# A change to a kernel

A Trainium2 kernel in Tile. Each change is traced through the code before it is run; then its result is given, and at the end why.

## The inputs

From the reference program:

~~~python
D_MODEL = 2048
BATCH = 1
SEQ = 128
DEPTH = 1
DEC_BATCH = 1
DEC_SEQ = 256
PAST_LEN = 128
GRID_W = 64
CHUNK = 128
EPS = 1e-6
M_HEADS = 4
M_DK = 256
M_DV = 256
M_WIDTH = M_HEADS * M_DV
R_HEADS = 8
R_DK = 128
R_DV = 128
R_WIDTH = R_HEADS * R_DV
ROPE_BASE = 10000.0
ROPE_FREQS = R_DK // 4
S_HEADS = 16
S_P = 64
S_GROUPS = 2
S_N = 128
S_WIDTH = S_HEADS * S_P
CONV_W = 4
CONV_CH = S_WIDTH + 2 * S_GROUPS * S_N
D_FF = 4 * D_MODEL
N_BRANCH = 3
IN_SIZES = (M_HEADS * M_DK, M_HEADS * M_DK, M_WIDTH, M_WIDTH, 2 * M_HEADS, 2 * M_HEADS,
            R_HEADS * R_DK, R_HEADS * R_DK, R_WIDTH, R_WIDTH,
            S_WIDTH, CONV_CH, 2 * S_HEADS,
            N_BRANCH * D_MODEL)
IN_COLS = sum(IN_SIZES)
kernel_name = "hybrid_mlstm_retnet_ssd_diffusion_step"
_first_inputs = setup_inputs
_narrow_inputs = setup_inputs
~~~

The reference program's inputs, by name, type and shape:

~~~text
x_prompt: float32 [1, 128, 2048]
x_sample: float32 [1, 256, 2048]
c: float32 [1, 2048]
state_mlstm_C: float32 [1, 1, 2, 4, 256, 256]
state_mlstm_n: float32 [1, 1, 2, 4, 256]
state_mlstm_m: float32 [1, 1, 2, 4]
state_ret: float32 [1, 1, 2, 8, 128, 128]
state_ssd: float32 [1, 1, 2, 16, 64, 128]
c_ctx: float32 [2048]
w_mod: float32 [1, 2048, 12288]
b_mod: float32 [1, 12288]
norm_mix_g: float32 [1, 2048]
norm_mlp_g: float32 [1, 2048]
w_in: float32 [1, 2048, 16944]
m_igate_b: float32 [1, 2, 4]
m_fgate_b: float32 [1, 2, 4]
m_norm_g: float32 [1, 1024]
r_decay: float32 [1, 2, 8]
r_norm_g: float32 [1, 1024]
s_conv_w: float32 [1, 4, 1536]
s_conv_b: float32 [1, 1536]
s_dt_bias: float32 [1, 2, 16]
s_a_log: float32 [1, 2, 16]
s_d: float32 [1, 16]
s_norm_g: float32 [1, 1024]
w_br_m: float32 [1, 1024, 2048]
w_br_r: float32 [1, 1024, 2048]
w_br_s: float32 [1, 1024, 2048]
w_out: float32 [1, 2048, 2048]
w_ff1: float32 [1, 2048, 8192]
w_ff2: float32 [1, 8192, 2048]
final_norm_g: float32 [2048]
~~~

## The kernel

This version passes the check below. Parts that the changes do not touch are left out, as marked.

~~~python
from collections import deque
from contextlib import ExitStack
import concourse.bass as bass
import concourse.tile as tile
from concourse import mybir
from concourse._compat import with_exitstack
F32 = mybir.dt.float32
F32R = mybir.dt.float32r
AF = mybir.ActivationFunctionType
ALU = mybir.AluOpType
PSUM = bass.MemoryType.PSUM
DRAM = bass.MemoryType.DRAM
D = 2048
T = 384
KT = D // 128
DFF = 8192
EPS = 1e-6
MQ, MK, MV, MO, MI = 0, 1024, 2048, 3072, 4096
RQ, RK, RV, RG = 4112, 5136, 6160, 7184
SZ, SX, SDT, GL = 8208, 9232, 10768, 10800
# ... lines 21 to 37 stand in the diff
                norm_mlp_g, w_in, m_igate_b, m_fgate_b, m_norm_g, r_decay, r_norm_g, s_conv_w, s_conv_b,
                s_dt_bias, s_a_log, s_d, s_norm_g, w_br_m, w_br_r, w_br_s, w_out, w_ff1, w_ff2,
# ... lines 40 to 46 stand in the diff
            kw = {"space": space} if space is not None else {"side": side, "reuse_waits": "tile"}
            self.p = self.st.enter_context(tc.tile_pool(name=name, bufs=1, **kw))
        def __call__(self, shape, name, bufs=1, tag=None, dt=F32):
            return self.p.tile(shape, dt, name=name, tag=tag or name, bufs=bufs)
        def close(self):
            self.st.close()
    psum = Pool("psum", space=PSUM)
    dram = Pool("dram", space=DRAM)
    cst = Pool("cst")
    strm = Pool("strm")
    hp = Pool("hp")
    P = {}
    def bank(name="sb"):
# ... lines 60 to 67 stand in the diff
        act.activation(out=out, in_=in_, func=AF.Copy, **kw)
    def tt(eng, out, a, b, op):
        eng.tensor_tensor(out=out, in0=a, in1=b, op=op)
    def bcast(ap, axis, n):
        u = ap.unsqueeze(axis)
        s = list(u.shape)
        s[axis] = n
        return u.to_broadcast(s)
    def mm(out, l, r, start=True, stop=True):
        pe.matmul(out, l, r, start=start, stop=stop)
    def tp(out, in_):
# ... lines 79 to 125 stand in the diff
            b.evac(b.ps)
            b.ps = None
            if b.post:
                b.post()
        pend_evac.clear()
    def later(n, fn):
        delayed.append([n, fn])
    def run_delayed(everything=False):
        cur = delayed[:]
        delayed.clear()
        for e in cur:
            e[0] -= 1
            if e[0] <= 0 or everything:
                e[1]()
            else:
                delayed.append(e)
    def bg_steps(n):
        while n and bg:
# ... lines 144 to 146 left out
            except StopIteration:
                bg.popleft()
    def drain():
# ... lines 150 to 156 stand in the diff
            if k0 == 0 and blk.sync:
                flush_evac()
# ... lines 159 to 165 stand in the diff
                if k0 == 0:
                    blk.ps = [gbank(), gbank()] + ([bank()] if blk.kind == "B5" else [])
                    if blk.kind == "B2":
                        mm(blk.ps[0], zcol, zero, True, False)
                for kk in range(uk):
                    k = k0 + kk
                    ah, al = blk.operand(k)
                    first, last = k == 0, k == blk.kt - 1
# ... lines 174 to 179 left out
                    else:
                        for t_ in range(3):
# ... lines 182 to 184 left out
                            else:
                                o = blk.ps[t_ // 2][:, 256 * (t_ % 2):256 * (t_ % 2) + 256]
                                st = first and t_ == 2
                            mm(o, ah[:, ts_], wh[:, kk], st, False)
# ... lines 189 to 196 stand in the diff
        flush_evac()
    cp = cst([128, CWID], "cp")
    def K(n):
        o, s = CW[n]
        return cp[:, o:o + s]
    ident, ones = K("ident"), K("ones")
    start = Pool("start", "right")
    xt = start([128, 3, D], "xt")
# ... lines 205 to 230 stand in the diff
    lg = cst([128, 16], "lg")
    sdv = cst([128, 16], "sdv")
    pool.memset(biasv, 0.0)
    pool.memset(alog, 0.0)
# ... lines 235 to 249 stand in the diff
    zcol = cs[0:1].bitcast(mybir.dt.bfloat16).rearrange("p k (m e) -> p (k m) e", e=8)[:, :, 4]
    pt = bank()
    tp(pt[:, 0:32], crow)
# ... lines 253 to 258 left out
    gmix, gmlp, b_sh, b_sc = (vec[:, 16 * i:16 * i + 16] for i in range(4))
    dve.tensor_scalar(out=b_sc, in0=b_sc, scalar1=1.0, scalar2=None, op0=ALU.add)
    gm, gr, gs = vec[:, 64:72], vec[:, 72:80], vec[:, 80:88]
# ... lines 262 to 268 stand in the diff
        dve.tensor_copy(out=vec[:, 64:164], in_=p[:, 0:100])
    scr_mod = dram([2, 2, D], "scr_mod")
    macc = cst([128, 2, 512], "macc")
# ... lines 272 to 308 stand in the diff
                dve.tensor_copy(out=shF[:, kk], in_=pv)
            else:
                dve.scalar_tensor_tensor(out=scF[:, kk], in0=pv, scalar=1.0, in1=bcast(gmlp[:, kk], 2, 2),
# ... lines 312 to 322 stand in the diff
    graw = start([128, KT, 48], "graw")
    scr_g = dram([3 * KT, 128, T], "scr_g")
# ... lines 325 to 383 stand in the diff
            t = start([128, T], "ht", bufs=2)
            for v, a, b in GRP:
                if k % 2:
                    act.activation(out=t[:, a:b], in_=p[:, a:b], func=AF.Identity, scale=scA[:, k, v:v + 1],
                                   bias=shA[:, k, v:v + 1])
                else:
                    dve.tensor_scalar(out=t[:, a:b], in0=p[:, a:b], scalar1=scA[:, k, v:v + 1],
# ... lines 391 to 452 stand in the diff
        pool.memset(gl_.bitcast(F32), 0.0)
        gv = graw[:, 8 * hf:8 * hf + 8]
        for lo_, n, w, o in ((0, 4, 4, 0), (16, 2, 16, 16)):
            src = gv[:, :, lo_:lo_ + n * w].rearrange("p k (a b) -> p k a b", a=n)
            dh = gh.rearrange("p k (a b) -> p k a b", b=32)[:, :, 0:n, o:o + w]
# ... lines 458 to 478 stand in the diff
        az = Pm([128, T], "az", bufs=2, tag="W")
        u, zp = (Pm([128, T], n, bufs=2, tag="sg") for n in ("u", "zp"))
        p, s = (Pm([128, T], n, bufs=2, tag="qs") for n in ("p_", "s_"))
        s2 = Pm([128, T], "s2")
        dve.scalar_tensor_tensor(out=az, in0=z, scalar=-1.0, in1=z, op0=ALU.mult, op1=ALU.max)
        dve.tensor_scalar(out=zp, in0=z, scalar1=K("sgn"), scalar2=0.0, op0=ALU.mult, op1=ALU.max)
# ... lines 485 to 501 left out
        act.copy(out=sh, in_=spl[64:128])
        yield
        av = Pm([64, 1], "av")
        mmv, dmv, dmm = K("mm")[0:64], K("dm")[0:64], K("dmm")[0:64]
        dve.scalar_tensor_tensor(out=av, in0=alog, scalar=-1.0, in1=dmv, op0=ALU.mult, op1=ALU.mult)
        y = u[0:64]
        dve.tensor_scalar(out=y, in0=spl[0:64], scalar1=av, scalar2=None, op0=ALU.mult)
# ... lines 509 to 514 stand in the diff
        yT = Pm([128, 192], "yT")
        dve.tensor_copy(out=yT, in_=yp[:, 0:192])
        yield
        cp_ = bank()
        for c_ in range(3):
# ... lines 520 to 522 left out
        act.copy(out=CS, in_=cp_[0:64, 0:T])
        yield
        R1, M = p[0:64], s[0:64]
        dve.tensor_scalar(out=R1, in0=z[0:64], scalar1=mmv, scalar2=None, op0=ALU.mult)
        dve.scalar_tensor_tensor(out=R1, in0=CS, scalar=dmm, in1=R1, op0=ALU.mult, op1=ALU.add)
        for c_ in range(3):
# ... lines 529 to 564 left out
        sp.dma_start(out=scr[0], in_=TT)
        sp.dma_start(out=scr[1], in_=E)
        sp.dma_start(out=scr[2], in_=CS)
        sp.dma_start(out=scr3, in_=e3[:, 0:3])
# ... lines 569 to 579 left out
        for q, src in enumerate((R1, Q2, Q3)):
# ... lines 581 to 589 left out
            else:
                dve.tensor_copy(out=colC, in_=pv)
                for d in range(2):
                    act.activation(out=colC[:, :, 32 * d:32 * d + 16], in_=colC[:, :, 32 * d:32 * d + 16], func=AF.Exp)
        yield
        tt(dve, wdt, colB, colC, ALU.mult)
# ... lines 596 to 602 stand in the diff
            t = Pm([128, 2, T], "qT", bufs=2)
            for i in range(2):
                act.copy(out=t[:, i], in_=ps[i][:, 0:T])
            heads[h] = {"q": t}
        return f
    def m_evac_k(h):
        def f(ps):
            t = Pm([128, 2, T], "kT", bufs=2)
            for i in range(2):
                dve.tensor_scalar(out=t[:, i], in0=ps[i][:, 0:T], scalar1=0.0625, scalar2=None, op0=ALU.mult)
            heads[h]["k"] = t
        return f
    def m_evac_v(h):
        def f(ps):
            t = Pm([128, 3, 258], "v1", bufs=2)
            pool.memset(t[:, :, 256:258], 1.0)
            act.copy(out=t[:, 0:2, 0:256], in_=r3(ps[0], 2))
            dve.tensor_copy(out=t[:, 2, 0:256], in_=ps[1][:, 0:256])
            heads[h]["v"] = t
            bg.append(m_scan(h))
        return f
    def m_scan(h):
# ... lines 625 to 637 left out
        for c_ in range(3):
# ... lines 639 to 642 left out
        act.copy(out=ktok[:, 2], in_=b1[:, 0:256])
        yield
        sT = bank()
        for c_ in range(3):
# ... lines 647 to 691 left out
        sq = Pm([128, 4], "sq", bufs=2)
        for c_ in range(3):
# ... lines 694 to 703 left out
            for d in range(2):
# ... lines 705 to 712 left out
                else:
                    dve.scalar_tensor_tensor(out=hb[:, c_], in0=p_[:, 0:256], scalar=r, in1=hb[:, c_],
                                             op0=ALU.mult, op1=ALU.add)
# ... lines 716 to 722 stand in the diff
        for t in range(2):
            p_ = bank()
# ... lines 725 to 729 left out
    def m_evac_o(h):
        def f(ps):
            for i in range(2):
                sg = Pm([128, T], "sg", bufs=2)
# ... lines 734 to 744 stand in the diff
    def m_end():
        p_ = bank()
        tp(p_[0:16, 0:128], nTt)
# ... lines 748 to 759 left out
    for h in range(4):
        strip(W, MO + 256 * h, KT, h_op, m_evac_o(h), pre=drain if h == 3 else None, post=m_end if h == 3 else None)
# ... lines 762 to 860 left out
        for c_ in range(3):
# ... lines 862 to 867 left out
        p_ = bank()
        cb = bank()
        for c_ in range(3):
# ... lines 871 to 922 left out
        def f(ps):
            Ps, y_s = P["s"], P["y_s"]
            if j == 0:
                SS["sqs"] = Ps([128, T], "sqs", tag="xc")
            sqs = SS["sqs"]
            for i in range(2):
                ct = 2 * j + i
                sz = Ps([128, T], "sz", bufs=2, tag="xp")
                act.activation(out=sz, in_=ps[i][:, 0:T], func=AF.Silu)
                tt(pool, y_s[:, ct], y_s[:, ct], sz, ALU.mult)
                s2 = Ps([128, T], "s2_", bufs=2, tag="ac")
                act.activation(out=sqs if ct == 0 else s2, in_=y_s[:, ct], func=AF.Square)
                if ct:
                    tt(pool, sqs, sqs, s2, ALU.add)
                pool.tensor_scalar(out=y_s[:, ct], in0=y_s[:, ct], scalar1=gs[:, ct:ct + 1], scalar2=None, op0=ALU.mult)
        return f
    def s_end():
        p_ = bank()
        mm(p_[:, 0:T], ones, SS["sqs"])
        run_delayed(True)
# ... lines 943 to 955 stand in the diff
        strip(W, SX + 256 * j, KT, h_op, s_conv(j))
    ahead = set((1, j) for j in range(8))
    def gate_ahead(b, j, pool_, tag):
        def f(ps):
            for i in range(2):
                sg = P[pool_]([128, T], "ga_", bufs=2, tag=tag)
                act.activation(out=sg, in_=ps[i][:, 0:T], func=AF.Sigmoid)
# ... lines 963 to 968 stand in the diff
        strip(W, SZ + 256 * j, KT, h_op, s_evac_z(j), pre=drain if j == 3 else None, post=(lambda: bg.append(s_end())) if j == 3 else None)
    RR = {}
    def r_begin():
# ... lines 972 to 975 left out
        for d in range(2):
            act.activation(out=RR["wk"][:, 8 * d:8 * d + 8], in_=lg[:, 8 * d:8 * d + 8], func=AF.Exp,
                           scale=K("wkp")[:, d:d + 1])
# ... lines 979 to 981 left out
    def r_evac_qk(p, which):
        def f(ps):
            Pr = P["r"]
            t = Pr([128, 3, 256], which + "tok", bufs=2)
            src = r_tok(ps)
            act.activation(out=t[:, 0], in_=src[0], func=AF.Copy, scale=1.0 if which == "q" else 128.0 ** -0.5)
            for c_ in (1, 2):
                cos, sin = (K(n + which)[:, 64 * c_ - 64:64 * c_] for n in ("cos", "sin"))
                t1, t2 = Pr([128, 4, 64], "rt1"), Pr([128, 4, 64], "rt2")
# ... lines 991 to 1000 left out
        def f(ps):
            t = P["r"]([128, 3, 256], "vtok", bufs=2)
            src = r_tok(ps)
            for c_ in range(3):
                act.copy(out=t[:, c_], in_=src[c_])
            heads[p]["v"] = t
            bg.append(r_scan(p))
        return f
    def r_scan(p):
        Pr = P["r"]
        Hd = heads.pop(p)
        qt, kt, v = Hd["q"], Hd["k"], Hd["v"]
# ... lines 1013 to 1018 left out
        for hh in range(2):
# ... lines 1020 to 1073 left out
            act.copy(out=o[:, hh], in_=op[:, 0:T])
            yield
            jk = Pr([128, T], "jk", tag="sg", bufs=2)
# ... lines 1077 to 1083 stand in the diff
        yield
# ... lines 1085 to 1098 left out
        def f(ps):
            for i in range(2):
                sg = P["r"]([128, T], "sg", bufs=2)
                act.activation(out=sg, in_=ps[i][:, 0:T], func=AF.Silu)
                tt(pool, sg, sg, RR[2 * p + i], ALU.mult)
                y_split(2 * p + i, sg)
        return f
    def r_end():
        run_delayed(True)
        P["r"].close()
        P["g"] = Pool("pg", "right")
# ... lines 1110 to 1115 stand in the diff
        strip(W, RV + 256 * p, KT, h_op, r_evac_v(p), "B2")
    for p in range(4):
        strip(W, RG + 256 * p, KT, h_op, r_evac_g(p), pre=drain if p == 3 else None, post=r_end if p == 3 else None)
# ... lines 1119 to 1121 left out
    seq = [(1, j) for j in range(8)] + [(0, j) for j in (4, 5, 6, 7, 0, 1, 2, 3)] + [(2, j) for j in range(8)]
# ... lines 1123 to 1129 left out
        def f(ps):
            sg = GG[n] = P["g"]([128, 2, T], "sg", bufs=3)
            for i in range(2):
                act.activation(out=sg[:, i], in_=ps[i][:, 0:T], func=AF.Sigmoid)
        return f
    def b_evac(n):
        def f(ps):
            b, j = seq[n]
            mg, sg = P["mg"], GG.pop(n)
            for i in range(2):
                k = 2 * j + i
                if b == 2:
                    tt(pool, sg[:, i], sg[:, i], P["Rs"], ALU.mult)
                if b == 1:
                    tt(dve, mg[:, k], ps[i][:, 0:T], sg[:, i], ALU.mult)
                else:
                    tt(dve, sg[:, i], ps[i][:, 0:T], sg[:, i], ALU.mult)
                    tt(pool, mg[:, k], mg[:, k], sg[:, i], ALU.add)
            g_load(n + 2)
# ... lines 1149 to 1169 left out
    def merged_end():
        mg_split(14)
        mg_split(15)
        P["g"].close()
# ... lines 1174 to 1185 stand in the diff
        for i in range(3):
            sp.dma_start(out=x2[:, i], in_=xsrc[i])
        P["o"] = Pool("po", "right")
# ... lines 1189 to 1198 left out
        def f(ps):
            x2, ga = P["x2"], P["ga"]
            q = slice(512 * n, 512 * n + 512)
            if n == 3:
                act.activation(out=P["r2"], in_=P["r2"], func=AF.Sqrt)
            for i in range(3):
                t = P["o"]([128, 512], "to", bufs=3)
                tt(dve, t, ps[i], ga[:, min(i, 1), q], ALU.mult)
                tt(dve if n == 3 else pool, x2[:, i, q], x2[:, i, q], t, ALU.add)
                act.activation(out=t, in_=x2[:, i, q], func=AF.Square, accum_out=P["sso"][:, i, n:n + 1])
            if n < 3:
                bg.append(x2_turn(n))
        return f
    def turn(k):
        p_ = bank()
# ... lines 1214 to 1217 left out
    def x2_turn(n):
        for k in range(4 * n, 4 * n + 4):
            yield
            turn(k)
    def norm2():
# ... lines 1223 to 1229 stand in the diff
            dve.tensor_scalar(out=dg[:, i], in0=ident, scalar1=r[:, i:i + 1], scalar2=None, op0=ALU.mult)
        for k in (12, 13):
            turn(k)
        p_ = bank()
# ... lines 1234 to 1238 left out
        hi = P["h2i"] = P["h2"]([128, KT, T], "h2i", dt=F32R)
        lo = P["h2l"] = P["h2"]([128, KT, T], "h2l", dt=F32R)
# ... lines 1241 to 1248 left out
                turn(14 + k)
# ... lines 1250 to 1257 stand in the diff
        P["rf"] = P["f"]([128, 3], "rf")
# ... lines 1259 to 1264 stand in the diff
        return P["ahi"][:, k], P["alo"][:, k]
    def f1_evac(j):
# ... lines 1267 to 1273 stand in the diff
                tt(dve, P["alo"][:, k], t, P["ahi"][:, k].bitcast(F32), ALU.subtract)
        return f
    def f2_evac(fc, n):
        def f(ps):
            x2 = P["x2"]
            q = slice(512 * n, 512 * n + 512)
# ... lines 1280 to 1286 stand in the diff
                    act.activation(out=t, in_=x2[:, i, q], func=AF.Square, accum_out=P["ssf"][:, i, n:n + 1])
                    if n < 3:
                        tt(pool, x2[:, i, q], x2[:, i, q], P["fg"][:, q], ALU.mult)
        return f
    def h2_end():
        P["h2"].close()
# ... lines 1293 to 1308 stand in the diff
        if i == 1:
            rnd(x2[:, i, 0:1536], x2[:, i, 0:1536], scale=r[:, i:i + 1])
# ... lines 1311 to 1335 left out
    cp = np.zeros((128, CWID), f)
# ... lines 1337 to 1351 left out
    pos = np.arange(256)
# ... lines 1353 to 1368 left out
def kernel(**inputs):
# ... lines 1370 to 1376 left out
    for name in ["cpack"] + _INS:
        a = _constants() if name == "cpack" else _np.ascontiguousarray(inputs[name])
        arrays[f"in_{name}_dram"] = a
        args.append(nc.dram_tensor(f"in_{name}_dram", a.shape, _mybir.dt.from_np(a.dtype), kind="ExternalInput").ap())
    for i, (shape, dtype) in enumerate(_OUTS):
        dt = _mybir.dt.from_np(_np.dtype(dtype))
        args.append(nc.dram_tensor(f"out_{i}_dram", shape, dt, kind="ExternalOutput").ap())
# ... lines 1384 to 1388 left out
~~~

## The check

Each version is built for the chip and then run in the instruction-level simulator with its race detector on. The run must end, and the outputs must be finite and agree with the reference within bounds. A version can fail by a data race, a semaphore race, a deadlock, NaN or inf, wrong values, a read of memory that it has not written, or a refusal by the build. The simulator fills memory that was never written with NaN and refuses most reads of bytes that still belong to an earlier tile. Tile gives a tile its slot at its first write; tiles of one tag take their slots in the order in which the code first writes them, while other ready work may be reordered; a deadlock over slots is found when the kernel is built. The race detector takes semaphore waits and drains, with what follows from them, as order. Queue order serves between TensorE's matmuls and transposes, except in the row-tile case below; on another engine it does not order a compute instruction's write after an earlier compute instruction's read, whatever the distance. It also counts as data races, when nothing orders them, two engines on one PSUM bank and 32-partition quadrant, reads included; two matmuls from different row tiles of one tiling mode into one bank and quadrant; and two Pool instructions in which different Q7 cores both read or both write the same 16 partitions, the cores being counted from each operand's start partition. A wait on an engine's compute instruction covers its earlier compute instructions. Most reads of SBUF or PSUM bytes last written under another tensor's name are refused, padding included.

## Change 1, to the kernel above

~~~diff
--- before.py
+++ after.py
@@ -21,17 +21,16 @@
 GRP = ((0, 0, 128), (1, 128, 384))
 CW = {}
 CWID = 0
-for _n, _s in (("ident", 128), ("triU", 128), ("triL", 128), ("relF", 128), ("relB", 128),
-               ("bigF", 128), ("bigB", 128), ("pqF", 128), ("pqB", 128),
-               ("cosq", 128), ("sinq", 128), ("cosk", 128), ("sink", 128), ("ones", 128),
-               ("wkp", 2), ("sel2", 2), ("mm", 1), ("dm", 1), ("dmm", 1), ("sgn", 1), ("eps", 1)):
+for _n, _s in (("ident", 128), ("wkp", 2), ("sel2", 2), ("mm", 1), ("dm", 1), ("dmm", 1), ("sgn", 1), ("eps", 2),
+               ("triU", 128), ("triL", 128), ("relF", 128), ("relB", 128), ("bigF", 128), ("bigB", 128),
+               ("pqF", 128), ("pqB", 128), ("cosq", 128), ("sinq", 128), ("cosk", 128), ("sink", 128), ("ones", 128)):
     CW[_n] = (CWID, _s)
     CWID += _s
-CWID += CWID % 2
+CW0 = CW["triU"][0]
 class Block:
     def __init__(self, kind, operand, evac, kt, post=None, pre=None, sync=False):
         self.kind, self.operand, self.evac, self.kt = kind, operand, evac, kt
-        self.post, self.pre, self.sync, self.ps = post, pre, sync, None
+        self.post, self.pre, self.sync, self.ps, self.pops = post, pre, sync, None, 0
 @with_exitstack
 def hybrid_step(ctx: ExitStack, tc: tile.TileContext, cpack, x_prompt, x_sample, c, state_mlstm_C,
                 state_mlstm_n, state_mlstm_m, state_ret, state_ssd, c_ctx, w_mod, b_mod, norm_mix_g,
@@ -40,7 +39,7 @@
                 final_norm_g, y_prompt, y_sample, new_C, new_n, new_m, new_ret, new_ssd):
     nc = tc.nc
     act, dve, pool, pe, sp = nc.scalar, nc.vector, nc.gpsimd, nc.tensor, nc.sync
-    RAWB, SPB = 3, 3
+    RAWB, SPB = 6, 3
     class Pool:
         def __init__(self, name, side="left", space=None):
             self.st = ExitStack()
@@ -60,8 +59,8 @@
         return psum([128, 512], name, bufs=3, tag="s")
     def gbank(name="gb"):
         return psum([128, 512], name, bufs=4, tag="g")
-    def raw_tile(name="raw"):
-        return strm([128, 2048], name, bufs=RAWB, tag="raw")
+    def raw_tile():
+        return strm([128, 1024], "raw", bufs=RAWB)
     def r3(ap, a):
         return ap.rearrange("p (a b) -> p a b", a=a)
     def rnd(out, in_, **kw):
@@ -79,47 +78,53 @@
         n = in_.shape[0]
         pe.transpose(out, in_, ident[0:n, 0:n])
     raw_list, unit_list = [], []
-    raws, splits = {}, {}
+    raws, splits, done = {}, {}, set()
     pos = {"raw": 0, "split": 0, "used": 0}
     pend_evac, bg, delayed = [], deque(), []
-    tune = {"bg": 1, "mods": False, "due": 0}
+    tune = {"bg": 1, "rate": 0.0, "due": 0.0, "pops": 3}
     mods = deque()
     def strip(w, c0, kt, operand, evac, kind="A", row0=0, post=None, pre=None, sync=False):
-        nk, ncol, uk = (4, 512, 2) if kind == "B5" else (8, 256, 4)
+        uk, ncol = (2, 512) if kind == "B5" else (4, 256)
         blk = Block(kind, operand, evac, kt, post, pre, sync)
-        for r in range(kt // nk):
-            a = row0 + r * nk * 128
-            src = w[a:a + nk * 128, c0:c0 + ncol].rearrange("(k p) f -> p k f", p=128)
-            raw_list.append((src, nk))
-            for u in range(nk // uk):
-                unit_list.append((blk, len(raw_list) - 1, u, r * nk + u * uk, uk))
-            tune["due"] += nk // uk
-            if mods and tune["mods"] and tune["due"] >= 4:
-                tune["due"] = 0
+        blk.pops = tune["pops"]
+        for k0 in range(0, kt, uk):
+            a = row0 + k0 * 128
+            raw_list.append((w[a:a + uk * 128, c0:c0 + ncol].rearrange("(k p) f -> p k f", p=128), uk))
+            unit_list.append((blk, len(raw_list) - 1, k0, uk))
+            tune["due"] += tune["rate"]
+            if mods and tune["due"] >= 1:
                 m = mods.popleft()
-                raw_list.append((mod_src(*m), 4))
-                unit_list.append((Block("M", m, None, KT), len(raw_list) - 1, 0, 0, 1))
-    def emit_raws(n=None):
-        while pos["raw"] < (len(raw_list) if n is None else n) and (n or pos["raw"] - pos["used"] < RAWB):
+                tune["due"] -= 3 if m[2] == 7 else 1
+                raw_list.append((mod_src(*m), 2))
+                unit_list.append((Block("M", m, None, KT), len(raw_list) - 1, 0, 1))
+    def raw_done(i):
+        done.add(i)
+        while pos["used"] in done:
+            done.discard(pos["used"])
+            pos["used"] += 1
+    def emit_raws():
+        while pos["raw"] < min(len(raw_list), pos["used"] + RAWB):
             src, nk = raw_list[pos["raw"]]
             t = raw_tile()
-            sp.dma_start(out=r3(t, nk) if nk else t, in_=src)
+            sp.dma_start(out=r3(t, nk), in_=src)
             raws[pos["raw"]] = t
             pos["raw"] += 1
     def emit_splits(n):
         while pos["split"] < min(n, len(unit_list)):
             i = pos["split"]
-            blk, ri, u, k0, uk = unit_list[i]
-            emit_raws(ri + 1)
+            blk, ri, k0, uk = unit_list[i]
+            emit_raws()
+            while ri not in raws:
+                pop_mods(1)
+                emit_raws()
             if blk.kind != "M":
-                s = raws[ri][:, 1024 * u:1024 * u + 1024]
+                s = raws.pop(ri)
                 hi = strm([128, 1024], "whi", bufs=SPB, dt=F32R)
                 lo = strm([128, 1024], "wlo", bufs=SPB, dt=F32R)
                 rnd(hi, s)
                 tt(dve, lo, s, hi.bitcast(F32), ALU.subtract)
                 splits[i] = (r3(hi, uk), r3(lo, uk))
-                if u == 1:
-                    pos["used"] += 1
+                raw_done(ri)
             pos["split"] += 1
     def flush_evac():
         for b in pend_evac:
@@ -150,7 +155,7 @@
         while bg:
             bg_steps(1)
     def run_units():
-        for i, (blk, ri, u, k0, uk) in enumerate(unit_list):
+        for i, (blk, ri, k0, uk) in enumerate(unit_list):
             emit_splits(i + SPB)
             emit_raws()
             run_delayed()
@@ -159,7 +164,7 @@
             if k0 == 0 and blk.pre:
                 blk.pre()
             if blk.kind == "M":
-                mod_tile(*blk.operand, raws.pop(ri))
+                mod_tile(*blk.operand, raws.pop(ri), ri)
                 continue
             else:
                 wh, wl = splits.pop(i)
@@ -189,8 +194,7 @@
                             mm(o, ah[:, ts_], wl[:, kk], False, False)
                             mm(o, al[:, ts_], wh[:, kk], False, last and (t_ > 0 or blk.kind == "B5"))
             bg_steps(tune["bg"])
-            for _ in range(min(3, len(dq))):
-                dq.popleft()()
+            pop_mods(blk.pops)
             flush_evac()
             if k0 + uk == blk.kt:
                 pend_evac.append(blk)
@@ -205,26 +209,15 @@
     xsrc = [x_prompt[0], x_sample[0, 0:128], x_sample[0, 128:256]]
     crow = start([32, 128], "crow")
     vr1 = start([64, 128], "vr1")
-    vr2 = start([84, 128], "vr2")
-    vr3 = start([16, 128], "vr3")
     def rows(v):
         return v.rearrange("(a b) -> a b", b=128)
     sp.dma_start(out=crow[0:16], in_=rows(c_ctx))
     sp.dma_start(out=crow[16:32], in_=rows(c[0]))
-    sp.dma_start(out=cp, in_=cpack)
+    sp.dma_start(out=cp[:, 0:CW0], in_=cpack[:, 0:CW0])
     for i in range(3):
         sp.dma_start(out=xt[:, i], in_=xsrc[i])
     for o, v in ((0, norm_mix_g[0]), (16, norm_mlp_g[0]), (32, b_mod[0, 0:D]), (48, b_mod[0, D:2 * D])):
         sp.dma_start(out=vr1[o:o + 16], in_=rows(v))
-    def load_vectors():
-        for o, n, v in ((0, 8, m_norm_g[0]), (8, 8, r_norm_g[0]), (16, 8, s_norm_g[0]), (72, 12, s_conv_b[0])):
-            sp.dma_start(out=vr2[o:o + n], in_=rows(v))
-        for w in range(4):
-            sp.dma_start(out=vr2[24 + 12 * w:36 + 12 * w], in_=rows(s_conv_w[0, w]))
-        for d in range(2):
-            for h in range(4):
-                o = d * 8 + h * 2
-                sp.dma_start(out=vr3[o:o + 2], in_=rows(state_mlstm_n[0, 0, d, h]))
     biasv = cst([128, 1], "biasv")
     alog = cst([64, 1], "alog")
     m0 = cst([64, 1], "m0")
@@ -235,15 +228,9 @@
     pool.memset(m0, 0.0)
     def colv(v):
         return v.rearrange("(a b) -> a b", b=1)
-    def load_small():
-        for d in range(2):
-            sp.dma_start(out=biasv[32 * d:32 * d + 4], in_=colv(m_igate_b[0, d]))
-            sp.dma_start(out=biasv[64 + 32 * d:68 + 32 * d], in_=colv(m_fgate_b[0, d]))
-            sp.dma_start(out=biasv[32 * d + 16:32 * d + 32], in_=colv(s_dt_bias[0, d]))
-            sp.dma_start(out=alog[32 * d + 16:32 * d + 32], in_=colv(s_a_log[0, d]))
-            sp.dma_start(out=m0[32 * d:32 * d + 4], in_=colv(state_mlstm_m[0, 0, d]))
-            sp.dma_start(out=lg[:, 8 * d:8 * d + 8], in_=r_decay[0, d].partition_broadcast(128))
-        sp.dma_start(out=sdv, in_=s_d[0].partition_broadcast(128))
+    later_loads = deque()
+    def load_later(dst, src):
+        later_loads.append(lambda: sp.dma_start(out=dst, in_=src))
     cs = cst([128, KT, 32], "cs")
     pool.memset(cs, 0.0)
     zero = cs[0:1].bitcast(mybir.dt.bfloat16)[:, :, 32:64]
@@ -262,7 +249,7 @@
     convw = vec[:, 88:136].rearrange("p (w t) -> p w t", w=4)
     convb = vec[:, 136:148]
     n0T = vec[:, 148:164]
-    def take_vectors():
+    def take_vectors(vr2, vr3):
         p = bank()
         tp(p[:, 0:84], vr2)
         tp(p[:, 84:100], vr3)
@@ -272,37 +259,32 @@
     dq = deque()
     def mod_src(m, q, r):
         o = m * D + 512 * q
-        return w_mod[0, 512 * r:512 * r + 512, o:o + 512].rearrange("(k p) f -> p k f", p=128)
-    def mod_tile(m, q, r, t):
-        t = r3(t, 4)
-        if r == 0:
-            bm = mod_tile.bm = cst([64, 512], "bm")
-            o = m * D + 512 * q
-            sp.dma_start(out=bm[0:1], in_=b_mod[0:1, o:o + 512])
+        return w_mod[0, 256 * r:256 * r + 256, o:o + 512].rearrange("(k p) f -> p k f", p=128)
+    def mod_init(m, q):
+        o = m * D + 512 * q
+        for v in range(2):
+            sp.dma_start(out=macc[0:1, v], in_=b_mod[0:1, o:o + 512])
+    def mod_begin():
+        if quarters:
+            m, q = quarters.popleft()
+            dq.extendleft((None, lambda: mod_init(m, q), None, lambda: pool.memset(macc, 0.0), None, None))
+    def mod_tile(m, q, r, t, ri):
+        t = r3(t, 2)
         def op(kk, v):
-            k = 4 * r + kk
-            if k == 0:
-                dve.tensor_scalar(out=macc[:, v], in0=t[:, kk], scalar1=cs[:, k, v:v + 1], scalar2=None, op0=ALU.mult)
-            else:
-                dve.scalar_tensor_tensor(out=macc[:, v], in0=t[:, kk], scalar=cs[:, k, v:v + 1], in1=macc[:, v],
-                                         op0=ALU.mult, op1=ALU.add)
-        def done():
-            pos["used"] += 1
-            if r == 3:
-                dq.append(lambda: mod_end(m, q, mod_tile.bm))
-        for kk in range(4):
-            for v in range(2):
-                dq.append(lambda kk=kk, v=v: op(kk, v))
-        dq.append(done)
-    def mod_end(m, q, bm):
+            dve.scalar_tensor_tensor(out=macc[:, v], in0=t[:, kk], scalar=cs[:, 2 * r + kk, v:v + 1], in1=macc[:, v],
+                                     op0=ALU.mult, op1=ALU.add)
+        def last():
+            op(1, 1)
+            raw_done(ri)
+        dq.extend((lambda: op(0, 0), lambda: op(0, 1), lambda: op(1, 0), last))
+        if r == 7:
+            dq.extend((None, lambda: mod_end(m, q)))
+    def mod_end(m, q):
         p = bank()
         if m in (3, 4):
             for j in range(4):
                 for v in range(2):
-                    o = p[:, 2 * j + v:2 * j + v + 1]
-                    f = slice(128 * j, 128 * j + 128)
-                    mm(o, macc[:, v, f], ones[:, 0:1], True, False)
-                    mm(o, bm[0:1, f], ones[0:1, 0:1], False, True)
+                    mm(p[:, 2 * j + v:2 * j + v + 1], macc[:, v, 128 * j:128 * j + 128], ones[:, 0:1])
             kk = slice(4 * q, 4 * q + 4)
             pv = r3(p[:, 0:8], 4)
             if m == 3:
@@ -312,11 +294,20 @@
                                          op0=ALU.add, op1=ALU.mult)
         else:
             for v in range(2):
-                mm(p[32 * v:32 * v + 32], ones[:, 0:32], macc[:, v], True, False)
-                mm(p[32 * v:32 * v + 32], ones[0:1, 0:32], bm[0:1], False, True)
-            act.copy(out=bm, in_=p[0:64])
+                mm(p[32 * v:32 * v + 32], ones[:, 0:32], macc[:, v])
+            row = macc[0:64, 0]
+            act.copy(out=row, in_=p[0:64])
             for v in range(2):
-                sp.dma_start(out=scr_mod[0 if m == 2 else 1, v:v + 1, 512 * q:512 * q + 512], in_=bm[32 * v:32 * v + 1])
+                later(1, lambda v=v: sp.dma_start(out=scr_mod[0 if m == 2 else 1, v:v + 1, 512 * q:512 * q + 512],
+                                                  in_=row[32 * v:32 * v + 1]))
+        mod_begin()
+    def pop_mods(n):
+        while n and dq:
+            f = dq.popleft()
+            if f is None:
+                break
+            f()
+            n -= 1
     ss = start([128, 3], "ss")
     rst = start([128, 3], "rst")
     acc = start([128, KT, T], "acc")
@@ -325,59 +316,72 @@
     junk = acc.rearrange("p k t -> p (k t)")
     for i in range(3):
         act.activation(out=junk[:, D * i:D * i + D], in_=xt[:, i], func=AF.Square, accum_out=ss[:, i:i + 1])
-    act.activation(out=rst, in_=ss, func=AF.Sqrt, scale=1.0 / D, bias=K("eps"))
+    act.activation(out=rst, in_=ss, func=AF.Sqrt, scale=1.0 / D, bias=K("eps")[:, 0:1])
     dve.reciprocal(out=rst, in_=rst)
     scA, shA, scF, shF = (cst([128, KT, 2], n) for n in ("scA", "shA", "scF", "shF"))
     hhi = hp([128, KT, T], "hhi", dt=F32R)
     hlo = hp([128, KT, T], "hlo", dt=F32R)
-    NG = 8
-    mraw, wraw, wsp, mps = {}, {}, {}, {}
-    def st_mod_load(i, m):
-        for hf in range(2):
-            t = start([128, 8, 256], "mraw", bufs=3)
-            o = m * D + 256 * i
-            sp.dma_start(out=t, in_=w_mod[0, 1024 * hf:1024 * hf + 1024, o:o + 256].rearrange("(k p) f -> p k f", p=128))
-            mraw[i, m, hf] = t
-    def st_w_load(i, hf):
-        t = raw_tile()
-        o = GL + D + 1024 * hf
-        sp.dma_start(out=r3(t, 2), in_=w_in[0, 256 * i:256 * i + 256, o:o + 1024].rearrange("(k p) f -> p k f", p=128))
-        wraw[i, hf] = t
-    def st_load(i):
-        if i < NG:
-            st_mod_load(i, 1)
-            st_w_load(i, 0)
-            st_mod_load(i, 0)
-            st_w_load(i, 1)
-    def st_gemv(i, m):
-        if i >= NG:
+    groups = [(k, 1) for k in range(4)] + [(k, 2) for k in range(4, KT, 2)]
+    NG = len(groups)
+    todo, mraw, wraw, wsp, mps = deque(), {}, {}, {}, {}
+    held = {"m": 0, "w": 0}
+    units = [(g, u) for g in range(NG) for u in range(2 * groups[g][1])]
+    for g, (k0, n) in enumerate(groups):
+        seq = [("m", (g, m, hf), w_mod[0, 1024 * hf:1024 * hf + D // n, m * D + 128 * k0:m * D + 128 * k0 + 128 * n], KT // n)
+               for m in (1, 0) for hf in range(n)]
+        ws = [("w", (g, u), w_in[0, 128 * k0:128 * k0 + 128 * n, GL + D + 1024 // n * u:GL + D + 1024 // n * u + 1024 // n], n)
+              for u in range(2 * n)]
+        todo.extend(seq + ws if n == 1 else seq[0:2] + ws[0:2] + seq[2:4] + ws[2:4])
+    def st_pump():
+        while todo and held[todo[0][0]] < (4 if todo[0][0] == "m" else RAWB):
+            kind, key, src, nk = todo.popleft()
+            held[kind] += 1
+            t = start([128, 2048], "mraw", bufs=4) if kind == "m" else raw_tile()
+            sp.dma_start(out=r3(t, nk), in_=src.rearrange("(k p) f -> p k f", p=128))
+            (mraw if kind == "m" else wraw)[key] = r3(t, nk)
+    def st_scale(g):
+        k0, n = groups[g]
+        xi = xt[:, :, 128 * k0:128 * k0 + 128 * n]
+        tt(pool, xi, xi, bcast(rst, 2, 128 * n), ALU.mult)
+    def st_gemv(g, m):
+        if g >= NG:
             return
+        n = groups[g][1]
         if m == 1:
-            mps[i] = bank("gemv")
-            xi = xt[:, :, 256 * i:256 * i + 256]
-            tt(pool, xi, xi, bcast(rst, 2, 256), ALU.mult)
-        o = 0 if m else 256
-        for hf in range(2):
-            t = mraw.pop((i, m, hf))
-            for kk in range(8):
-                k, g = 8 * hf + kk, kk % 4
-                mm(mps[i][32 * g:32 * g + 32, o:o + 256], cs[:, k], t[:, kk], k < 4, k >= 12)
+            mps[g] = bank("gemv")
+        o = 0 if m else 128 * n
+        for hf in range(n):
+            t = mraw.pop((g, m, hf))
+            nk = KT // n
+            for kk in range(nk):
+                k = nk * hf + kk
+                q = k % 4
+                mm(mps[g][32 * q:32 * q + 32, o:o + 128 * n], cs[:, k], t[:, kk], k < 4, k >= 12)
+            held["m"] -= 1
         if m == 0:
-            r = macc[:, i % 2]
-            act.copy(out=r, in_=mps.pop(i))
-            mps[i] = r
-    def st_build(i):
-        if i >= NG:
+            p = mps.pop(g)
+            mps[g] = macc[:, g % 2, 0:256 * n]
+            act.copy(out=mps[g], in_=p[:, 0:256 * n])
+            if g + 1 < NG:
+                st_scale(g + 1)
+        st_pump()
+    def st_vec(g):
+        if g >= NG:
             return
-        r = mps.pop(i)
+        k0, n = groups[g]
+        r = mps.pop(g)
         p = bank()
-        for j in range(4):
+        for j in range(2 * n):
             mm(p[:, 2 * j:2 * j + 2], r[:, 128 * j:128 * j + 128], K("sel2"))
-        kk = slice(2 * i, 2 * i + 2)
-        tt(dve, scA[:, kk], r3(p[:, 0:4], 2), bcast(b_sc[:, kk], 2, 2), ALU.add)
+        kk = slice(k0, k0 + n)
+        tt(dve, scA[:, kk], r3(p[:, 0:2 * n], n), bcast(b_sc[:, kk], 2, 2), ALU.add)
         tt(dve, scA[:, kk], scA[:, kk], bcast(gmix[:, kk], 2, 2), ALU.mult)
-        tt(dve, shA[:, kk], r3(p[:, 4:8], 2), bcast(b_sh[:, kk], 2, 2), ALU.add)
-        for k in (2 * i, 2 * i + 1):
+        tt(dve, shA[:, kk], r3(p[:, 2 * n:4 * n], n), bcast(b_sh[:, kk], 2, 2), ALU.add)
+    def st_build(g):
+        if g >= NG:
+            return
+        k0, n = groups[g]
+        for k in range(k0, k0 + n):
             p = bank()
             for c_ in range(3):
                 tp(p[:, 128 * c_:128 * c_ + 128], xt[:, c_, 128 * k:128 * k + 128])
@@ -391,62 +395,48 @@
                                       scalar2=shA[:, k, v:v + 1], op0=ALU.mult, op1=ALU.add)
             rnd(hhi[:, k], t)
             tt(dve, hlo[:, k], t, hhi[:, k].bitcast(F32), ALU.subtract)
-    def st_split(n):
-        i, u = divmod(n, 4)
-        if i >= NG:
+    def st_split(i):
+        if i >= len(units):
             return
-        s_ = r3(wraw[i, u // 2], 2)[:, :, 512 * (u % 2):512 * (u % 2) + 512]
-        hi = strm([128, 2, 512], "whi", bufs=SPB, dt=F32R)
-        lo = strm([128, 2, 512], "wlo", bufs=SPB, dt=F32R)
+        g, u = units[i]
+        n = groups[g][1]
+        w = 1024 // n
+        s_ = wraw.pop((g, u))
+        hi = strm([128, n, w], "whi", bufs=SPB, dt=F32R)
+        lo = strm([128, n, w], "wlo", bufs=SPB, dt=F32R)
         rnd(hi, s_)
         tt(dve, lo, s_, hi.bitcast(F32), ALU.subtract)
-        wsp[n] = (hi, lo)
-    def st_unit(n):
-        i, u = divmod(n, 4)
-        st_split(n + 2)
-        wh, wl = wsp.pop(n)
-        for c_ in range(4):
+        wsp[i] = (hi, lo)
+        held["w"] -= 1
+        st_pump()
+    def st_half(i, half):
+        g, u = units[i]
+        k0, n = groups[g]
+        if half:
+            st_split(i + 2)
+        wh, wl = wsp[i]
+        nc_ = 8 // n
+        for c_ in range(nc_ // 2 * half, nc_ // 2 * half + nc_ // 2):
             p = gbank()[:, 0:T]
             q = slice(128 * c_, 128 * c_ + 128)
-            for kk in range(2):
-                k = 2 * i + kk
+            for kk in range(n):
+                k = k0 + kk
                 mm(p, wh[:, kk, q], hhi[:, k], kk == 0, False)
                 mm(p, wh[:, kk, q], hlo[:, k], False, False)
-                mm(p, wl[:, kk, q], hhi[:, k], False, kk == 1)
-            a = acc[:, 4 * u + c_]
-            if i == 0:
+                mm(p, wl[:, kk, q], hhi[:, k], False, kk == n - 1)
+            a = acc[:, nc_ * u + c_]
+            if g == 0:
                 act.copy(out=a, in_=p)
+            elif n == 1 and c_ % 2:
+                t = start([128, T], "at", bufs=2)
+                act.copy(out=t, in_=p)
+                tt(pool, a, a, t, ALU.add)
             else:
                 tt(dve, a, a, p, ALU.add)
-                if i == NG - 1:
+                if g == NG - 1:
                     act.activation(out=a, in_=a, func=AF.Sigmoid)
-    st_load(0)
-    load_vectors()
-    st_load(1)
-    st_split(0)
-    st_split(1)
-    st_gemv(0, 1)
-    st_gemv(0, 0)
-    st_build(0)
-    for i in range(NG):
-        if i:
-            st_load(i + 1)
-        if i == 2:
-            load_small()
-            sp.dma_start(out=graw[:, :, 0:16], in_=w_in[0, :, MI:MI + 16].rearrange("(k p) f -> p k f", p=128))
-            sp.dma_start(out=graw[:, :, 16:48], in_=w_in[0, :, SDT:SDT + 32].rearrange("(k p) f -> p k f", p=128))
-            take_vectors()
-        st_unit(4 * i)
-        st_gemv(i + 1, 1)
-        st_unit(4 * i + 1)
-        st_gemv(i + 1, 0)
-        st_unit(4 * i + 2)
-        st_build(i + 1)
-        st_unit(4 * i + 3)
-    def h_op(k):
-        return hhi[:, k], hlo[:, k]
-    gps = gbank()
-    for hf in range(2):
+    gates_w = []
+    def g_prep(hf):
         gh = strm([128, 8, 128], "gh", bufs=SPB, dt=F32R, tag="whi")
         gl_ = strm([128, 8, 128], "gl_", bufs=SPB, dt=F32R, tag="wlo")
         pool.memset(gh.bitcast(F32), 0.0)
@@ -458,21 +448,73 @@
             dl = gl_.rearrange("p k (a b) -> p k a b", b=32)[:, :, 0:n, o:o + w]
             rnd(dh, src)
             tt(dve, dl, src, dh.bitcast(F32), ALU.subtract)
-        for kk in range(8):
-            k = 8 * hf + kk
-            mm(gps[:, 0:T], gh[:, kk], hhi[:, k], k == 0, False)
-            mm(gps[:, 0:T], gh[:, kk], hlo[:, k], False, False)
-            mm(gps[:, 0:T], gl_[:, kk], hhi[:, k], False, k == KT - 1)
+        gates_w.append((gh, gl_))
+    st_pump()
+    st_scale(0)
+    st_gemv(0, 1)
+    st_gemv(0, 0)
+    st_vec(0)
+    st_build(0)
+    st_split(0)
+    st_split(1)
+    def st_m1(g):
+        st_gemv(g, 1)
+    def st_m0(g):
+        st_gemv(g, 0)
+    nxt = {1: {0: (st_m1,), 1: (st_m0,), 2: (st_vec, st_build)}, 2: {1: (st_m1,), 3: (st_m0,), 4: (st_vec,), 5: (st_build,)}}
+    i = 0
+    for g, (k0, n) in enumerate(groups):
+        if g == 4:
+            vr2, vr3 = start([84, 128], "vr2", tag="vr1"), start([16, 128], "vr3", tag="crow")
+            load_later(graw[:, :, 16:48], w_in[0, :, SDT:SDT + 32].rearrange("(k p) f -> p k f", p=128))
+            load_later(graw[:, :, 0:16], w_in[0, :, MI:MI + 16].rearrange("(k p) f -> p k f", p=128))
+            load_later(cp[:, CW0:], cpack[:, CW0:])
+            for o, n_, v in ((0, 8, m_norm_g[0]), (8, 8, r_norm_g[0]), (16, 8, s_norm_g[0]), (72, 12, s_conv_b[0])):
+                load_later(vr2[o:o + n_], rows(v))
+            load_later(vr2[24:72], s_conv_w[0].rearrange("w (a b) -> (w a) b", b=128))
+            load_later(vr3, state_mlstm_n[0, 0].rearrange("d h (t p) -> (d h t) p", p=128))
+            for d in range(2):
+                load_later(biasv[32 * d:32 * d + 4], colv(m_igate_b[0, d]))
+                load_later(biasv[64 + 32 * d:68 + 32 * d], colv(m_fgate_b[0, d]))
+                load_later(biasv[32 * d + 16:32 * d + 32], colv(s_dt_bias[0, d]))
+                load_later(alog[32 * d + 16:32 * d + 32], colv(s_a_log[0, d]))
+                load_later(m0[32 * d:32 * d + 4], colv(state_mlstm_m[0, 0, d]))
+            load_later(lg, r_decay[0].rearrange("d h -> (d h)").partition_broadcast(128))
+            load_later(sdv, s_d[0].partition_broadcast(128))
+        if g == NG - 1:
+            take_vectors(vr2, vr3)
+        for h_ in range(4 * n):
+            if g == NG - 1 and h_ in (4, 6):
+                g_prep(h_ // 2 - 2)
+            st_half(i + h_ // 2, h_ % 2)
+            if later_loads:
+                later_loads.popleft()()
+            for f in nxt[n].get(h_, ()):
+                f(g + 1)
+        i += 2 * n
+    def h_op(k):
+        return hhi[:, k], hlo[:, k]
+    gps = gbank()
+    for k in range(KT):
+        gh, gl_ = gates_w[k // 8]
+        mm(gps[:, 0:T], gh[:, k % 8], hhi[:, k], k == 0, False)
+        mm(gps[:, 0:T], gh[:, k % 8], hlo[:, k], False, False)
+        mm(gps[:, 0:T], gl_[:, k % 8], hhi[:, k], False, k == KT - 1)
+    for r_ in range(2):
+        t = raws[r_] = raw_tile()
+        sp.dma_start(out=r3(t, 4), in_=w_in[0, 512 * r_:512 * r_ + 512, MQ:MQ + 256].rearrange("(k p) f -> p k f", p=128))
+    pos["raw"] = 2
     for j in range(4):
         sp.dma_start(out=scr_g[KT + 4 * j:KT + 4 * j + 4].rearrange("k p t -> p k t"), in_=acc[:, 4 * j:4 * j + 4])
     start.close()
+    gt = Pool("gt", "right")
     ypm = Pool("ypm", "right")
     Pm = P["m"] = Pool("pm", "right")
-    colA, colB, colC, colE = (cst([128, 3, 64], n) for n in ("colA", "colB", "colC", "colE"))
-    wdt = cst([128, 3, 64], "wdt")
+    colA, colB, colC, colE = (gt([128, 3, 64], n) for n in ("colA", "colB", "colC", "colE"))
+    wdt = gt([128, 3, 64], "wdt")
     scr = dram([3, 64, T], "scr")
     scr3 = dram([64, 3], "scr3")
-    asc = cst([128, 64, 3], "asc")
+    asc = gt([128, 64, 3], "asc")
     def gates():
         z = Pm([128, T], "z", bufs=2, tag="W")
         act.activation(out=z, in_=gps[:, 0:T], func=AF.Identity, bias=biasv)
@@ -509,6 +551,7 @@
         nm = Pm([64, 1], "nm")
         dve.tensor_scalar(out=nm, in0=mmv, scalar1=-1.0, scalar2=None, op0=ALU.mult)
         dve.scalar_tensor_tensor(out=y, in0=sh, scalar=nm, in1=y, op0=ALU.mult, op1=ALU.add)
+        yield
         yp = bank()
         for c_ in range(3):
             tp(yp[:, 64 * c_:64 * c_ + 64], y[:, 128 * c_:128 * c_ + 128])
@@ -596,7 +639,7 @@
         sp.dma_start(out=asc, in_=scr3.partition_broadcast(128))
         yield
     y_m = ypm([128, 8, T], "y_m")
-    nTt = cst([128, 16], "nTt")
+    nTt = gt([128, 16], "nTt")
     heads = {}
     def m_evac_q(h):
         def f(ps):
@@ -716,7 +759,7 @@
             jk = Pm([128, 256], "jk", bufs=1)
             act.activation(out=jk, in_=hb[:, c_], func=AF.Square, accum_out=sq[:, c_:c_ + 1])
             yield
-        act.activation(out=sq[:, 0:3], in_=sq[:, 0:3], func=AF.Sqrt, scale=1.0 / 256, bias=K("eps"))
+        act.activation(out=sq[:, 0:3], in_=sq[:, 0:3], func=AF.Sqrt, scale=1.0 / 256, bias=K("eps")[:, 0:1])
         dve.reciprocal(out=sq[:, 0:3], in_=sq[:, 0:3])
         tt(pool, hb, hb, bcast(sq[:, 0:3], 2, 256), ALU.mult)
         yield
@@ -734,11 +777,13 @@
                 act.activation(out=sg, in_=ps[i][:, 0:T], func=AF.Sigmoid)
                 tt(pool, y_m[:, 2 * h + i], y_m[:, 2 * h + i], sg, ALU.mult)
         return f
-    mods.extend((m, q, r) for m in (4, 3, 2, 5) for q in range(4) for r in range(4))
+    quarters = deque((m, q) for m in (2, 4, 3, 5) for q in range(4))
+    mods.extend((m, q, r) for m, q in quarters for r in range(8))
+    mod_begin()
+    tune.update(rate=0.6, pops=3)
     W = w_in[0]
     bg.append(gates())
     for h in range(4):
-        tune["mods"] = True
         strip(W, MQ + 256 * h, KT, h_op, m_evac_q(h))
         strip(W, MK + 256 * h, KT, h_op, m_evac_k(h))
         strip(W, MV + 256 * h, KT, h_op, m_evac_v(h), "B2")
@@ -943,13 +988,14 @@
         P["s"].close()
         P["hl"] = Pool("hl", "right")
         Rs = P["Rs"] = P["hl"]([128, T], "Rs")
-        act.activation(out=Rs, in_=p_[:, 0:T], func=AF.Sqrt, scale=1.0 / 1024, bias=K("eps"))
+        act.activation(out=Rs, in_=p_[:, 0:T], func=AF.Sqrt, scale=1.0 / 1024, bias=K("eps")[:, 0:1])
         dve.reciprocal(out=Rs, in_=Rs)
         P["yhi"] = P["hl"]([128, 8, T], "yhi", dt=F32R)
         P["ylo"] = [None] * 8
         P["r"] = Pool("pr", "right")
         r_begin()
         yield
+    tune["rate"] = 0.0
     strip(W, SX + 1024, KT, h_op, s_conv(4))
     strip(W, SX + 1280, KT, h_op, s_conv(5))
     for j in range(4):
@@ -963,6 +1009,7 @@
                 later(1, lambda i=i, sg=sg: sp.dma_start(out=scr_g[b * KT + 2 * j + i], in_=sg))
         ahead.add((b, j))
         strip(W, GL + b * D + 256 * j, KT, h_op, f)
+    tune.update(rate=0.25, pops=2)
     for j in range(4):
         gate_ahead(0, j, "s", "ac")
     for j in range(4):
@@ -1077,7 +1124,7 @@
             tt(dve, jk, o[:, hh], o[:, hh], ALU.mult)
             rh = rs[:, 3 * hh:3 * hh + 3]
             dve.tensor_reduce(out=rh, in_=r3(jk, 3), axis=mybir.AxisListType.X, op=ALU.add)
-            act.activation(out=rh, in_=rh, func=AF.Sqrt, scale=1.0 / 128, bias=K("eps"))
+            act.activation(out=rh, in_=rh, func=AF.Sqrt, scale=1.0 / 128, bias=K("eps")[:, 0:1])
             dve.reciprocal(out=rh, in_=rh)
             tt(pool, r3(o[:, hh], 3), r3(o[:, hh], 3), bcast(rh, 2, 128), ALU.mult)
         yield
@@ -1110,6 +1157,7 @@
         P["mg"] = P["g"]([128, KT, T], "mg")
         g_load(0)
         g_load(1)
+    tune.update(rate=0.25, pops=2)
     for p in range(4):
         strip(W, RQ + 256 * p, KT, h_op, r_evac_qk(p, "q"), "B2")
         strip(W, RK + 256 * p, KT, h_op, r_evac_qk(p, "k"), "B2")
@@ -1174,12 +1222,16 @@
         P["hl"].close()
         P["ys"].close()
         ypm.close()
+        gt.close()
         x2_begin()
+    tune.update(rate=0.6, pops=3)
     after = {7: lambda: load_branch(y_m), 15: lambda: load_branch(P["y_s"]), 23: merged_end}
     for n, (b, j) in enumerate(seq):
         if (b, j) not in ahead:
             strip(W, GL + b * D + 256 * j, KT, h_op, g_evac(n), post=mh_begin if n == 23 else None)
         strip((w_br_m, w_br_r, w_br_s)[b][0], 256 * j, 8, y_op, b_evac(n), post=after.get(n))
+    print("mods left", len(mods))
+    tune.update(rate=0.25, pops=2)
     def x2_begin():
         P["x"] = Pool("px", "right")
         x2 = P["x2"] = P["x"]([128, 3, D], "x2")
@@ -1223,7 +1275,7 @@
         drain()
         o, x2, r = P["o"], P["x2"], P["r2"]
         dve.tensor_reduce(out=r, in_=P["sso"], axis=mybir.AxisListType.X, op=ALU.add)
-        act.activation(out=r, in_=r, func=AF.Sqrt, scale=1.0 / D, bias=K("eps"))
+        act.activation(out=r, in_=r, func=AF.Sqrt, scale=1.0 / D, bias=K("eps")[:, 0:1])
         dve.reciprocal(out=r, in_=r)
         dg = o([128, 3, 128], "dg2")
         for i in range(3):
@@ -1250,8 +1302,6 @@
         o.close()
         P["f"] = Pool("pf", "right")
         P["gf"] = P["f"]([128, 2, D], "gf")
-        for v in range(2):
-            sp.dma_start(out=P["gf"][:, v], in_=scr_mod[1, v].partition_broadcast(128))
         P["ahi"] = P["f"]([128, KT, T], "ahi", dt=F32R)
         P["alo"] = P["f"]([128, KT, T], "alo", dt=F32R)
         P["ssf"] = P["f"]([128, 3, 4], "ssf")
@@ -1259,6 +1309,8 @@
         dve.memset(P["rf"], 1.0)
     for n in range(4):
         strip(w_out[0], 512 * n, KT, m_op, o_evac(n), "B5", post=norm2 if n == 3 else None)
+    print("mods left", len(mods))
+    tune.update(rate=0.75, pops=4)
     def h2_op(k):
         return P["h2i"][:, k], P["h2l"][:, k]
     def a_op(k):
@@ -1267,7 +1319,7 @@
         def f(ps):
             for i in range(2):
                 k = 2 * j + i
-                t = macc[:, i, 0:T]
+                t = P["f"]([128, T], "tr", bufs=2, tag="t2")
                 act.activation(out=t, in_=ps[i][:, 0:T], func=AF.Relu)
                 tt(pool, t, t, t, ALU.mult)
                 rnd(P["ahi"][:, k], t)
@@ -1280,7 +1332,7 @@
             if fc == 3 and n == 3:
                 act.activation(out=P["rf"], in_=P["rf"], func=AF.Sqrt)
             for i in range(3):
-                t = macc[:, i % 2]
+                t = P["f"]([128, 512], "t2", bufs=2)
                 tt(dve, t, ps[i], P["gf"][:, min(i, 1), q], ALU.mult)
                 tt(dve if fc == 3 and n == 3 else pool, x2[:, i, q], x2[:, i, q], t, ALU.add)
                 if fc == 3:
@@ -1293,16 +1345,23 @@
         P["e"] = Pool("pe", "left")
         P["fg"] = P["e"]([128, D], "fg")
         sp.dma_start(out=P["fg"], in_=final_norm_g.partition_broadcast(128))
+    def gf_load():
+        while dq:
+            pop_mods(1)
+        run_delayed(True)
+        for v in range(2):
+            sp.dma_start(out=P["gf"][:, v], in_=scr_mod[1, v].partition_broadcast(128))
     for fc in range(4):
         for j in range(8):
             strip(w_ff1[0], 2048 * fc + 256 * j, KT, h2_op, f1_evac(j), sync=fc == 0 and j == 0,
-                  post=h2_end if fc == 3 and j == 7 else None)
+                  pre=gf_load if fc == 0 and j == 7 else None, post=h2_end if fc == 3 and j == 7 else None)
         for n in range(4):
             strip(w_ff2[0], 512 * n, KT, a_op, f2_evac(fc, n), "B5", row0=2048 * fc)
+    print("mods left", len(mods))
     run_units()
     x2, r = P["x2"], P["rf"]
     dve.tensor_reduce(out=r, in_=P["ssf"], axis=mybir.AxisListType.X, op=ALU.add)
-    act.activation(out=r, in_=r, func=AF.Sqrt, scale=1.0 / D, bias=K("eps"))
+    act.activation(out=r, in_=r, func=AF.Sqrt, scale=1.0 / D, bias=K("eps")[:, 0:1])
     dve.reciprocal(out=r, in_=r)
     dst = [y_prompt[0], y_sample[0, 0:128], y_sample[0, 128:256]]
     for i in (1, 0, 2):
~~~

### Trace

1. Hunks in order.
- Constants: `cp` is reordered, with CW0 = 138 small columns first and `eps` widened to 2.
- `Block.pops` is new. `RAWB` goes from 3 slots of 8 KiB to 6 slots of 4 KiB.
- `strip`, `emit_raws`, `emit_splits`: one raw per unit, an in-order `raw_done` window, and modulation tiles of 256 rows inserted at `tune["rate"]`.
- Modulation: `bm` is gone. The bias is DMAed into `macc[0:1]` after a memset. `mod_end` stores through `later`, then `mod_begin` queues the next quarter.
- Start phase: ten groups (4 single, 6 double), `st_pump`, `at`, `mraw` with 4 buffers, late small loads, `g_prep` on tags whi/wlo.
- `colA`..`asc` and `nTt` move to pool `gt`. Quarter order becomes 2, 4, 3, 5.
- Rates are set per phase. `f1_evac`/`f2_evac` use tag `t2`. The `gf` load moves to `gf_load`, the `pre` of ff1 strip j = 7.

2. Early constants. `cp[:, 0:CW0]` holds ident, wkp, sel2, the masks and eps: 128+2+2+1+1+1+1+2 = 138. Start-phase code uses `ident`, `sel2` and `eps`. `ones` lies above 138 and is first read in `mod_end`. The later loads number 3+4+2+10+2 = 21, popped one per `st_half` from g = 4. Groups 4 to 8 give 40 halves before `take_vectors`, so `vr2`, `vr3` and `graw` are written by then. Row layout: `vr2[24:72]` is row 24+12w+a and `vr3` is 8d+2h+t, both as before.

3. Start space. xt 24576, acc 24576, mraw 32768, graw 3072, ht 3072, at 3072, crow and vr1 1024, about 92.2 KB. hp is 49152 and strm 24576+24576 = 49152. cst is about cp 7208, macc 4096, cs 2048, vec 656, small ones 700. The sum is near 205300 bytes against about 212,800, over 7 KB to spare.

4. Start loads. Does `st_pump` starve `st_split`? The first pump takes m,m,w,w of g0 and of g1, then stops at 4 m held. `st_gemv(0,1)` and `st_gemv(0,0)` free two, giving g2's m,m,w,w (w = 6). Splits 0 and 1 free two w. At h = 1 `st_split(2)` wants g1's w0, which is loaded. Double groups ask for 4 m each, interleaved with w, after their predecessors are popped. No missing key appears.

5. GEMV bank. For n = 1, k = 0..3 start the four quadrants at columns 0:128. The m = 0 group starts only after the m = 1 group has ended, so cleared bits hurt no open sum. All 128 rows and 256n columns are written before `act.copy`. This holds.

6. `g_prep` at h = 4 of the last group: whi holds units 2 and 3 plus gh0, three slots. At h = 6 gh1 takes unit 2's slot, whose last matmul was traced at h = 5. No slot cycle.

7. Main window. Units and raws are 1:1. `emit_splits(i+3)` needs raw i+2, so it blocks only if `used` ≤ i-4. A modulation tile that old has already been queued by `mod_tile`, so `pop_mods(1)` makes progress. Raw j is traced only after `raw_done` of j-6. The loop ends.

8. Quarter turnover. `extendleft` reverses the tuple: None, None, memset, None, mod_init, None. In `run_units` the two Nones end two `pop_mods` calls, and `run_delayed` traces the `later(1, ...)` DMA of `row` before the memset. The sum over 128 partitions adds bias row 0 once, so the arithmetic is right. The order depends on `run_delayed` running between pops. `gf_load` does `while dq: pop_mods(1)` and only then `run_delayed(True)`, so a turnover inside it would trace the memset first. Is one inside it?

9. Count the insertions. A quarter costs 7×1+3 = 10 of `due`. Quarter n's last tile enters once cumulative due reaches 10n-2, so the sixteenth, (5,3), needs 158. Due collected:
- M: 16 strips × 4 units × 0.6 = 38.4.
- SX: rate 0.
- gate_ahead(0, 0..3) and SZ: 32 units × 0.25 = 8.
- RQ, RK, RV, RG: 64 × 0.25 = 16.
- Branches: 12 GL strips not in `ahead` (48 units) and 24 branch strips of kt 8 (48 units), 96 × 0.6 = 57.6.
- w_out: 4 strips × 8 units × 0.25 = 8.
- ff1 j = 0..6: 28 × 0.75 = 21.

Total 149.0. Could a left-out line hold another strip? The input columns are all used up: Q, K, V, O, R four times, Z, six SX, gates 0 and 2. Gate 1 is made in the start phase and the small gate columns go through `graw`. Moving gate strips among phases could not plausibly supply the missing 9.

10. Fifteen quarters are in `unit_list` before strip j = 7 (148 is reached at ff1 unit 27: 128+20.25 = 148.25). After that `due` is 149-150 = -1. All eight tiles of (5,3) are inserted during j = 7 and the strips behind it.

11. `gf_load` runs as `pre` at k0 = 0 of j = 7. It empties `dq`, which cannot contain (5,3) tiles because their units come later. It then traces `sp.dma_start(out=P["gf"][:, v], in_=scr_mod[1, v].partition_broadcast(128))`, reading 2048 columns. Columns 1536:2048 of `scr_mod[1]` are written only by `mod_end(5, 3)`, which is traced later. Tile orders by traced order, so that write waits behind the read. The read therefore meets DRAM that nothing has written, on every schedule. `gf` is never loaded again.

12. The same call also meets step 8. The last (5,2) tile was inserted after unit 27 of 28, so only one strip unit (4 pops) follows it, and `mod_end(5,2)` sits behind a None. It likely falls inside `gf_load`. There the memset and `mod_init` precede the row store, leaving row 0 = bias and row 32 = 0 for columns 1024:1536. That is finite and wrong, and shows only after the unwritten read.

13. Other places. `gt` is opened before `ypm` and closed after it, so the stack order holds. Quarters 1 to 4 (m = 2) need 38 of 38.4 and are ready for `x2_begin`. Quarters for m = 4 and 3 need 118 by norm2, and 120 is reached before w_out. `t2` tiles are written before they are read.

14. Ranking: the unwritten quarter of `scr_mod[1]` read in `gf_load` is certain and is met before the wrong values of step 12. The expected failure is a read of never-written memory, with NaN from it as the nearest alternative label.

Verdict before the run: it reads memory that it has not written, or goes out of bounds (chance of passing: 8 in 100).

### Result

The version produced NaN or inf.

~~~text
NonfiniteError: scr_mod_107 has 65536 nan elements, 25%
~~~

## Trying a fix

Steps 9 to 11 found this. The 65536 NaN elements, 25%, are 128 partitions by 512 of the 2048 columns of `scr_mod`: quarter (5,3). It needs 158 of `due`, against 149. The repair tried here is to supply 9 earlier and trace row stores before the memset (steps 8, 12).

~~~diff
--- before.py
+++ after.py
@@ -268,5 +268,5 @@
         if quarters:
             m, q = quarters.popleft()
-            dq.extendleft((None, lambda: mod_init(m, q), None, lambda: pool.memset(macc, 0.0), None, None))
+            dq.extendleft((None, lambda: mod_init(m, q), None, lambda: pool.memset(macc, 0.0), None))
     def mod_tile(m, q, r, t, ri):
         t = r3(t, 2)
@@ -298,8 +298,12 @@
             row = macc[0:64, 0]
             act.copy(out=row, in_=p[0:64])
-            for v in range(2):
-                later(1, lambda v=v: sp.dma_start(out=scr_mod[0 if m == 2 else 1, v:v + 1, 512 * q:512 * q + 512],
-                                                  in_=row[32 * v:32 * v + 1]))
+            def store():
+                for v in range(2):
+                    sp.dma_start(out=scr_mod[0 if m == 2 else 1, v:v + 1, 512 * q:512 * q + 512],
+                                 in_=row[32 * v:32 * v + 1])
         mod_begin()
+        if m in (2, 5):
+            dq.appendleft(store)
+        dq.appendleft(None)
     def pop_mods(n):
         while n and dq:
@@ -1225,5 +1229,5 @@
         gt.close()
         x2_begin()
-    tune.update(rate=0.6, pops=3)
+    tune.update(rate=0.75, pops=4)
     after = {7: lambda: load_branch(y_m), 15: lambda: load_branch(P["y_s"]), 23: merged_end}
     for n, (b, j) in enumerate(seq):
~~~

The 96 branch-phase units now add 72 instead of 57.6, so `due` reaches 163.4 before strip j = 7, and 158 falls about at ff1 unit 21. `gf_load` then empties `dq` with every store in it, always ahead of the next memset. No tile is added. The risks are bank order under the shifted `mod_end` calls, a left-out line that reads `delayed`, and a second fault that the NaN hid. Chance of passing: 80 in 100.

The patched version passed the check.

The run confirms that all of (5,3) is now stored before `gf_load` reads `scr_mod`. The patched version was not run on a chip. The rate cures that fault; the store kept in `dq` before the memset mends step 12 as well, but no run tested that hunk alone. The branch phase gives up the change's 0.6 and 3 for 0.75 and 4. The sum of 149, and so 163.4, rests on step 9's reading of left-out strips.

## Why change 1 failed

The deciding rule comes from the code: the only writer of a quarter must be traced before the only load of `gf`, and emptying `dq` does not trace the modulation units that still lie ahead in `unit_list`. On a chip, the failing version would multiply by whatever that DRAM held, so harm is likely (not run). Before the change these lines were protected by one tile per 4 units: 280 units before `w_out` allow 70 insertions for 64 tiles.

The trace in hindsight. The place was right, but the kind of failure was not: step 14's "expected failure is a read of never-written memory" came out as `NonfiniteError`, which it held only as the alternative. Steps 9 to 11 decided it.

Step 9 rested on a guess about left-out strips; the single missing quarter supports it, since it puts the sum between 148 and 158. Step 12's second fault, the `row` store traced after the memset, is not shown by the message. The patched version mends it in the order of `dq`, but at its rates (5,2) is already complete at about the eighth `w_ff1` unit, so `gf_load` likely meets no turnover and the pass does not test that part.

To carry over. When background work is metered by a rate and its consumer flushes only the queue of already issued pieces, sum the rate over all units before the consumer and compare it with what the last piece needs.
